# A change to a kernel

A Trainium2 kernel in raw Bass. Each change is traced through the code before it is run; then its result is given, and at the end why.

## The inputs

From the reference program:

~~~python
D_MODEL = 1024
BATCH = 1
SEQ = 512
DEPTH = 2
DEC_BATCH = 1
DEC_SEQ = 64
PAST_LEN = 1024
CHUNK = 64
Q_BLOCK = 128
N_HEADS = 8
QK_NOPE = 64
QK_ROPE = 32
QK_HEAD = QK_NOPE + QK_ROPE
V_HEAD = 64
Q_LORA = 256
KV_LORA = 128
ROPE_THETA = 10000.0
ATTN_WIDTH = N_HEADS * V_HEAD
GMLP_GROUPS = 8
GMLP_GROUP_DIM = 64
GMLP_WIDTH = GMLP_GROUPS * GMLP_GROUP_DIM
GMLP_CHUNK = 128
MIX_WIDTH = ATTN_WIDTH + GMLP_WIDTH
IN_COLS = Q_LORA + KV_LORA + QK_ROPE + 2 * GMLP_WIDTH
SPLITS = (Q_LORA, Q_LORA + KV_LORA, Q_LORA + KV_LORA + QK_ROPE,
          Q_LORA + KV_LORA + QK_ROPE + GMLP_WIDTH)
D_FF = ((-(-8 * D_MODEL // 3) + 255) // 256) * 256
EPS = 1e-6
NEG_INF = -1e30
kernel_name = 'hybrid_mla_gmlp_stream_step'
_drawn_inputs = setup_inputs
def setup_inputs(seed: int = 0) -> dict:
    key = jax.random.key(seed)
    ks = jax.random.split(key, 26)
    def nrm(k, shape, scale):
        return scale * jax.random.normal(k, shape, jnp.float32)
    def gain(k, shape):
        return 1.0 + 0.02 * jax.random.normal(k, shape, jnp.float32)
    return {
        'x_prompt': nrm(ks[0], (BATCH, SEQ, D_MODEL), 1.0),
        'x_sample': nrm(ks[1], (DEC_BATCH, DEC_SEQ, D_MODEL), 1.0),
        'cache_ckv': nrm(ks[2], (DEPTH, DEC_BATCH, PAST_LEN, KV_LORA), 1.0),
        'cache_krope': nrm(ks[3], (DEPTH, DEC_BATCH, PAST_LEN, QK_ROPE), 1.0),
        'g_mix': gain(ks[4], (DEPTH, D_MODEL)),
        'w_in': nrm(ks[5], (DEPTH, D_MODEL, IN_COLS), D_MODEL ** -0.5),
        'g_q_lora': gain(ks[6], (DEPTH, Q_LORA)),
        'w_q_up': nrm(ks[7], (DEPTH, Q_LORA, N_HEADS * QK_HEAD), Q_LORA ** -0.5),
        'g_qn': gain(ks[8], (DEPTH, QK_NOPE)),
        'g_qr': gain(ks[9], (DEPTH, QK_ROPE)),
        'g_kv_lora': gain(ks[10], (DEPTH, KV_LORA)),
        'g_kr': gain(ks[11], (DEPTH, QK_ROPE)),
        'w_kv_up': nrm(ks[12], (DEPTH, KV_LORA, N_HEADS * (QK_NOPE + V_HEAD)), KV_LORA ** -0.5),
        'g_kn': gain(ks[13], (DEPTH, QK_NOPE)),
        'gm_ln_g': gain(ks[14], (DEPTH, GMLP_GROUPS, GMLP_GROUP_DIM)),
        'gm_ln_b': nrm(ks[15], (DEPTH, GMLP_GROUPS, GMLP_GROUP_DIM), 0.02),
        'gm_w_s': nrm(ks[16], (DEPTH, GMLP_GROUPS, GMLP_CHUNK, GMLP_CHUNK), GMLP_CHUNK ** -0.5),
        'gm_b_s': 1.0 + nrm(ks[17], (DEPTH, GMLP_GROUPS, GMLP_CHUNK), 0.1),
        'g_out_att': gain(ks[18], (DEPTH, N_HEADS, V_HEAD)),
        'g_out_gm': gain(ks[19], (DEPTH, GMLP_GROUPS, GMLP_GROUP_DIM)),
        'w_o': nrm(ks[20], (DEPTH, MIX_WIDTH, D_MODEL), MIX_WIDTH ** -0.5),
        'g_ffn': gain(ks[21], (DEPTH, D_MODEL)),
        'w_gate': nrm(ks[22], (DEPTH, D_MODEL, D_FF), D_MODEL ** -0.5),
        'w_up': nrm(ks[23], (DEPTH, D_MODEL, D_FF), D_MODEL ** -0.5),
        'w_down': nrm(ks[24], (DEPTH, D_FF, D_MODEL), D_FF ** -0.5),
    }
def setup_inputs(seed=0):
    import zlib
    import numpy as np
    out = dict(_drawn_inputs(seed))
    spreads = {}
    factors = {'g_q_lora': 3.794,
     'g_qn': 3.848,
     'g_qr': 8.0,
     'g_kr': 2.697,
     'g_kn': 4.231,
     'gm_ln_g': 2.796,
     'gm_ln_b': 2.779,
     'g_out_att': 3.657,
     'g_out_gm': 3.891,
     'g_ffn': 3.585}
    for name, (base, spread) in spreads.items():
        noise = np.random.default_rng([zlib.crc32(name.encode()), seed]).standard_normal(out[name].shape)
        drawn = base * np.exp(spread * noise) if base else spread * noise
        out[name] = __import__('jax').numpy.asarray(drawn.astype(out[name].dtype))
    for name, factor in factors.items():
        out[name] = (out[name] * factor).astype(out[name].dtype)
    return out
~~~

## The kernel

This version passes the check below. Parts that the changes do not touch are left out, as marked.

~~~python
from contextlib import ExitStack
import numpy as np
import concourse.bass as bass
from concourse import mybir
D_MODEL, SEQ, DEC, DEPTH, PAST = 1024, 512, 64, 2, 1024
HEADS, NOPE, ROPE, VDIM = 8, 64, 32, 64
QK = NOPE + ROPE
Q_LORA, KV_LORA = 256, 128
GROUPS, GDIM = 8, 64
WIDTH = GROUPS * GDIM
D_FF = 2816
CHUNK = 64
EPS = 1e-6
SCALE = float(QK) ** -0.5
NEG_INF = -1e30
THETA = 10000.0
P = 128
TOK = SEQ + DEC
HALF = TOK // 2
KT = D_MODEL // P
TILE_AT = [0, 128, 256, 384, TOK - P]
NT = len(TILE_AT)
PT_ = SEQ // P
CACHE_TILES = PAST // P
S_KEYS = PAST + DEC
ALL_KEYS = S_KEYS + SEQ
KV_KR = KV_LORA + ROPE
BLOCK = 2048
# ... lines 29 to 37 left out
G_MIX, G_FFN, G_QL, G_BS, G_OUT = 0, 16, 32, 36, 52
G_QN, G_KN = 68, 70
G_BS_S = 72
G_ROWS = 88
class Unit:
    def __init__(self, n, done, before, freed):
        self.n, self.bank, self.done, self.before, self.freed = n, n % 8, done, before, freed
class Ring:
# ... lines 46 to 49 left out
    def add(self, sem, with_last=False):
        if not with_last:
            self.values[sem] = self.values.get(sem, 0) + 1
        self.done += 1
        u = Unit(len(self.units), self.done, self.before(), (sem, self.values[sem]))
        self.units.append(u)
        return u
    def skip(self):
        self.units.append(Unit(len(self.units), self.done, None, self.before()))
    def repeat(self, first, times):
        body = self.units[first:]
        size = len(body)
        sem = body[0].freed[0]
        assert size % 8 == 0 and all(u.freed[0] == sem for u in body)
        per = len({u.freed[1] for u in body})
        for t in range(1, times):
            for u in body:
                self.units.append(Unit(len(self.units), u.done + size * t, self.before(),
                                       (sem, u.freed[1] + per * t)))
        self.done += size * (times - 1)
        self.values[sem] += per * (times - 1)
        for j, u in enumerate(body):
            steady = self.units[first + size + j].before
            u.before = (sem, steady[1] - per)
# ... lines 74 to 96 left out
S_TILES, P_TILES = prep_tiles()
PREPS = len(S_TILES) + len(P_TILES)
SPREADS = CACHE_TILES + PT_
S_SPANS = [(0, 512), (512, 512), (1024, 64)]
S_TRANS = [(0, 4), (4, 4), (8, 1)]
HEAD_PAIRS = HEADS // 2
# ... lines 103 to 120 stand in the diff
        L["q"] = [[ring.add("qlat_out") for _ in range(2)] for _ in range(2)]
        slots.used(w[0], L["q"][-1][-1])
        L["ss1"] = ring.add("sumsq_out")
        L["kv"] = [ring.add("kv_out") for _ in range(NT)]
# ... lines 125 to 154 left out
        for n in range(HEAD_PAIRS + 2):
# ... lines 156 to 159 left out
            if 1 <= n <= HEAD_PAIRS:
                steps[n - 1]["t"] = [ring.add("pt_dve"), ring.add("pt_act"), ring.add("pt_dve")]
            if n >= 2:
                steps[n - 2]["o"] = ring.add("o_out")
        prep(L["p_preps"], P_TILES, range(2, len(P_TILES) + 2))
# ... lines 165 to 177 stand in the diff
            ring.skip()
        L["wo"] = [[ring.add("wo_added", with_last=h > 0) for h in range(2)] for _ in range(KT)]
        for j, n in enumerate(L["w_o"]):
            slots.used(n, L["wo"][2 * j + 1][1])
# ... lines 182 to 189 left out
        def down_units(n):
            out = [[ring.add("ffn_out", with_last=h > 0) for h in range(2)] for _ in range(KT)]
            slots.used(n, out[-1][1])
            return out
        L["ffn_in"] = [slots.load() for _ in range(2)]
# ... lines 195 to 202 stand in the diff
        L["body"] = [(pair_units(n[3 * s]), down_units(n[3 * s + 1]), pair_units(n[3 * s + 2]))
                     for s in range(2)]
        size, per = L["body_size"], L["body_per"] = ring.repeat(first, BODIES)
# ... lines 206 to 208 left out
        L["last_u"] = [ring.units[u[0].n + size * (BODIES - 1)] for u in L["body"][1][2]]
        L["last_slot"] = slots.load()
        L["last"] = down_units(L["last_slot"])
        plan.append(L)
# ... lines 213 to 219 stand in the diff
        def place(name, shape, dtype, at):
            size = 4 * int(np.prod(shape[1:]))
            place_at[name] = (at, at + size)
            assert at % 32 == 0 and at + size <= nc.sbuf_top, (name, at, size)
            return nc.alloc_sbuf_tensor_at(name, shape, dtype, offset=at)
        at = -(-nc.sbuf_base // 32) * 32
# ... lines 226 to 255 left out
        rb = place("rb", [P, TOK], F32, at + 4 * TOK)
        at += 8 * TOK
        ug = place("ug", [P, NT, WIDTH], F32, at)
# ... lines 259 to 279 left out
        wide_g = place("wide_g", [P, NT * WIDTH], F32, at - 24 * HEADS * QK)
        wide_o = place("wide_o", [P, 2, WIDTH], F32, at - 24 * HEADS * QK + 4 * NT * WIDTH)
        p_sb = place("p_sb", [P, 2, S_KEYS], F32, at)
# ... lines 283 to 302 left out
        gT = place("gT", [P, G_ROWS], F32, at)
        at += 4 * G_ROWS
        gq = place("gq", [P, 8], F32, at)
        at += 32
        ident = place("ident", [P, P], F32, at)
        g_in = place("g_in", [P, P], F32, at + 512)
# ... lines 309 to 319 left out
        r_tok = place("r_tok", [P, 8], F32, at)
        at += 32
        r_q = place("r_q", [P, 8], F32, at)
# ... lines 323 to 330 stand in the diff
        at += 64
        ps = sems.enter_context(nc.psum_tensor("ps", [P, 8, 512], F32))
        S = {}
        def sem(name):
            S[name] = sems.enter_context(nc.semaphore(name))
            return S[name]
        full = sem("full")
# ... lines 338 to 344 stand in the diff
        hi_split, lo_split = sem("hi_split"), sem("lo_split")
        gq_ready = sem("gq_ready")
        hs_hi_done, hs_lo_done = sem("hs_hi_done"), sem("hs_lo_done")
        squared, summed = sem("squared"), sem("summed")
        ms_ready, rs_ready = sem("ms_ready"), sem("rs_ready")
        r_ready, rq_ready = sem("r_ready"), sem("rq_ready")
        ckv_normed, kr_turned = sem("ckv_normed"), sem("kr_turned")
        v_centred, v_squared, vn_done = sem("v_centred"), sem("v_squared"), sem("vn_done")
        sq_free, tile_normed, kr_spread = sem("sq_free"), sem("tile_normed"), sem("kr_spread")
        nm_ready, wsT_masked = sem("nm_ready"), sem("wsT_masked")
        gm_squared, gm_normed = sem("gm_squared"), sem("gm_normed")
        o_squared, o_normed = sem("o_squared"), sem("o_normed")
        m_hi, m_lo = sem("m_hi"), sem("m_lo")
        silu_done, gate_done = sem("silu_done"), sem("gate_done")
        act_hi_done, act_lo_done = sem("act_hi_done"), sem("act_lo_done")
        dve_chain, pool_chain = sem("dve_chain"), sem("pool_chain")
        rows_stored, v_stored, y_stored = sem("rows_stored"), sem("v_stored"), sem("y_stored")
        def bank(u, rows=slice(0, P), cols=512):
            return ps[rows, u.bank, 0:cols]
# ... lines 364 to 376 left out
        def emptied(eng, u):
            eng.wait_ge(S[u.freed[0]], u.freed[1])
        def filled(eng, u):
            eng.wait_ge(full, u.done)
        block = sems.enter_context(nc.Block())
        @block.sync
        def _(sp):
# ... lines 384 to 395 left out
            def small(l):
                if l:
                    sp.wait_ge(m_lo, l)
                loads = [(ws_in[:, :, :], a["gm_w_s"][l].rearrange("g i j -> i g j")),
# ... lines 400 to 453 left out
        def _(pool):
# ... lines 455 to 487 left out
            for l, L in enumerate(plan):
# ... lines 489 to 513 left out
                def prep(t):
# ... lines 515 to 519 left out
                    if tile != CACHE_TILES:
                        if seq >= 4:
                            filled(pool, L["preps"][seq - 4]["turn"][1])
                        src = cache_kr[:, tile, :] if tile < CACHE_TILES else kr_n[:, tile - CACHE_TILES - 1, :]
# ... lines 524 to 552 left out
                def scale_gate(no, f):
                    pool.wait_ge(silu_done, no)
                    pool.tensor_tensor(gate[:, f, :], gate[:, f, :], rb[:, :], ALU.mult).then_inc(gate_done, 1)
# ... lines 556 to 572 left out
        def _(act):
            def w_high(n, size=BLOCK):
                k = slots.raw[n]
                act.wait_ge(raw_loaded[n % 2], 16 * (n // 2 + 1))
                if k >= 2:
                    filled(act, slots.last[raw_of[k - 2]])
                act.activation(w_hi[:, k % 2, 0:size], raw[:, n % 2, 0:size], ACT.Copy).then_inc(hi_split, 1)
            act.wait_ge(g_zeroed, 1)
            loads = [(row, slice(0, P), a[name].rearrange("l (k p) -> (l k) p", p=P))
                     for row, name in ((G_MIX, "g_mix"), (G_FFN, "g_ffn"), (G_QL, "g_q_lora"))]
            loads.append((G_BS, slice(0, P), a["gm_b_s"].rearrange("l g i -> (l g) i")))
            loads.append((G_BS_S, slice(DEC, P), a["gm_b_s"][:, :, 0:DEC].rearrange("l g i -> (l g) i")))
            for l in range(DEPTH):
# ... lines 586 to 598 stand in the diff
                               ACT.Copy).then_inc(S["x_turned_act"], 1)
            def high_part(k, gcol):
                act.activation(hs_hi[:, k, :], xT[:, k, :], ACT.Copy, scale=gT[:, gcol + k:gcol + k + 1]
                               ).then_inc(hs_hi_done, 1)
            def square(m, k):
                if k >= 2:
# ... lines 605 to 613 stand in the diff
                    if l:
                        emptied(act, plan[l - 1]["last"][k][0])
                    high_part(k, G_MIX + KT * l)
                    square(2 * l, k)
                w_high(L["w_in"][1], KT * KV_KR)
                def prep_first(t):
                    seq, tile = t["seq"], t["tile"]
                    if seq >= 2 or l:
                        act.wait_ge(sq_free, PREPS * l + seq - 1)
# ... lines 623 to 626 left out
                    if t["what"] == "q":
                        if seq == 0:
                            act.wait_ge(rq_ready, l + 1)
                        elif L["preps"][seq - 2]["what"] == "q":
                            act.wait_ge(tile_normed, PREPS * l + seq - 1)
                        for e, u in enumerate(t["up"]):
                            filled(act, u)
                            src = bank(u, cols=4 * QK).rearrange("p (h c) -> p h c", c=QK)
                            act.activation(sq[:, seq % 2, 4 * e:4 * e + 4, :], src, ACT.Square,
                                           scale=r_q[:, tile:tile + 1])
                            act.activation(tm[:, seq % 4, 4 * e:4 * e + 4, :], src, ACT.Copy,
                                           scale=r_q[:, tile:tile + 1]).then_inc(S["qz_out"], 1)
                        return
                    uk, uv = t["up"]
                    rows = slice(0, key_tile(tile)[1])
                    src = bank(uk, rows).rearrange("p (h c) -> p h c", c=NOPE)
                    filled(act, uk)
                    act.activation(sq[rows, seq % 2, :, 0:NOPE], src, ACT.Square)
                    act.activation(tm[rows, seq % 4, :, 0:NOPE], src, ACT.Copy).then_inc(S["k_out"], 1)
                    filled(act, uv)
                    dst = v_s[rows, tile, :] if tile <= CACHE_TILES else v_p[:, tile - CACHE_TILES - 1, :]
                    act.activation(dst, bank(uv, rows), ACT.Copy).then_inc(S["v_out"], 1)
                def prep_turned(t):
                    tile, u = t["tile"], t["turn"][1]
                    filled(act, u)
                    src = ps[0:QK, u.bank, :].rearrange("p (h c) -> p h c", h=4)
                    if t["what"] == "q":
                        act.wait_ge(gq_ready, 2)
                        scale = gq[0:QK, l:l + 1]
                        if tile == PT_:
                            dst, src = qT_s[:, 4:8, :], src[:, :, DEC:P]
                        else:
                            dst = qT_p[:, 4:8, tile * P:(tile + 1) * P]
                    else:
                        scale = 1.0
                        c, w = key_tile(tile)
                        src = src[:, :, 0:w]
# ... lines 664 to 673 left out
                for m in range(2):
                    for h in range(2):
                        u = L["q"][m][h]
                        filled(act, u)
                        cols = slice(h * HALF, (h + 1) * HALF)
                        act.activation(gate[:, m, cols], bank(u, cols=HALF), ACT.Square)
                        act.activation(qlatT[:, m, cols], bank(u, cols=HALF), ACT.Copy,
                                       scale=gT[:, G_QL + 2 * l + m:G_QL + 2 * l + m + 1]).then_inc(S["qlat_out"], 1)
# ... lines 682 to 684 left out
                for j, (name, dst) in enumerate((("v0", gv), ("v1", gv), ("u0", ug), ("u1", ug))):
# ... lines 686 to 690 left out
                    for t in range(NT):
                        u = L[name][t]
                        filled(act, u)
                        act.activation(dst[:, t, (j % 2) * COLS:(j % 2 + 1) * COLS], bank(u, cols=COLS),
                                       ACT.Gelu_apprx_tanh, scale=r_tok[:, t:t + 1]).then_inc(S["gelu_out"], 1)
# ... lines 696 to 714 left out
                def sample_pt(n):
# ... lines 716 to 719 left out
                    act.activation(pT[:, n % 2, 4:8, :], bank(u).rearrange("p (j c) -> p j c", j=4),
                                   ACT.Copy).then_inc(S["pt_act"], 1)
                for n, st in enumerate(L["s_steps"]):
                    act.wait_ge(nm_ready, STEPS * l + n + 1)
# ... lines 724 to 742 stand in the diff
                    else:
                        last = max(m for m, step in enumerate(P_STEPS) if step[0] == g - 1)
                        emptied(act, L["p_steps"][last]["o"])
# ... lines 746 to 750 left out
                def prompt_pt(m):
                    if m % 2:
                        return
                    i, _, nh = P_STEPS[m]
                    u = L["p_steps"][m]["t"]
                    filled(act, u)
                    if m >= 2:
                        filled(act, L["p_steps"][m - 2]["o"])
                    w = nh * (i + 1)
                    act.activation(pT[:, 0, 0:w, :], bank(u, cols=w * P).rearrange("p (j c) -> p j c", j=w),
                                   ACT.Copy).then_inc(S["pt_act"], 1)
                for m, (i, _, nh) in enumerate(P_STEPS):
                    st = L["p_steps"][m]
                    act.wait_ge(nm_ready, STEPS * l + HEAD_PAIRS + m + 1)
                    if m >= 2:
                        filled(act, L["p_steps"][m - 2]["t"])
# ... lines 767 to 779 stand in the diff
                    if k == KT:
                        emptied(act, L["mt"][KT])
                        act.activation(hs_hi[:, :, SEQ:TOK], ms_sb[:, :, :], ACT.Copy).then_inc(m_hi, 1)
# ... lines 783 to 786 left out
                    act.activation(hs_hi[:, k, 0:SEQ], bank(u), ACT.Copy, scale=gT[:, g:g + 1]).then_inc(m_hi, 1)
# ... lines 788 to 806 left out
                with act.Fori(0, BODIES) as i:
                    def high(n):
                        k = slots.raw[n]
                        act.wait_ge(raw_loaded[n % 2], i * 48 + 16 * (n // 2 + 1))
                        act.wait_ge(full, i * size + (slots.last[raw_of[k - 2] + 6].done - size))
# ... lines 812 to 824 left out
            for t in range(NT):
                u = y_units[t][1]
                rows = slice(0, P if t < PT_ else DEC)
                filled(act, u)
                act.activation(x_tm[rows, t, WIDTH:2 * WIDTH], bank(u, rows), ACT.Copy).then_inc(S["y_act"], 1)
        @block.vector
        def _(dve):
# ... lines 832 to 836 left out
            def root(l, name, n, rows, scale, ins_in=None):
                src = ms[rows, 0:n] if ins_in is None else ins_in
                dve.tensor_scalar(ms[rows, 0:n], src, scale, EPS, ALU.mult, ALU.add).then_inc(ms_ready, 1)
                dve.wait_ge(rs_ready, root_no(l, name))
            def low(dst, src, gain, hi):
# ... lines 842 to 859 stand in the diff
            def r_by_token(l, name, u, no):
                filled(dve, u)
                dve.tensor_scalar(ms[:, 0:NT], bank(u, cols=NT), 1.0 / D_MODEL, EPS, ALU.mult, ALU.add
# ... lines 863 to 866 left out
                dve.tensor_copy(r_tok[:, 0:NT], rs[:, 0:NT]).then_inc(r_ready, 1)
                dve.wait_ge(r_ready, no)
            for l, L in enumerate(plan):
# ... lines 870 to 888 left out
                dve.wait_ge(layer_loaded, 16 * SMALL * (l + 1))
# ... lines 890 to 935 left out
                def prep_asked(t):
# ... lines 937 to 948 left out
                    rows = slice(0, key_tile(tile)[1])
# ... lines 950 to 958 left out
                def prep_normed(t):
                    seq, tile = t["seq"], t["tile"]
                    nope, rope = prep_cols(t)
                    rows = slice(0, P if t["what"] == "q" else key_tile(tile)[1])
# ... lines 963 to 978 left out
                def prep_turned(t):
                    tile, u = t["tile"], t["turn"][0]
                    filled(dve, u)
                    src = ps[0:QK, u.bank, :].rearrange("p (h c) -> p h c", h=4)
                    if t["what"] == "q":
                        if tile == PT_:
                            dst, src = qT_s[:, 0:4, :], src[:, :, DEC:P]
# ... lines 986 to 988 left out
                    else:
                        c, w = key_tile(tile)
                        src = src[:, :, 0:w]
# ... lines 992 to 1002 left out
                def v_affine(n):
                    row = {3: 0, 6: 1}.get(n)
# ... lines 1005 to 1031 left out
                for n in range(HEAD_PAIRS + 2):
                    if n >= HEAD_PAIRS:
                        preps_run(L["p_preps"], [n - HEAD_PAIRS])
                    if n < HEAD_PAIRS:
                        st = L["s_steps"][n]
                        for e, ((c, w), u) in enumerate(zip(S_SPANS, st["s"])):
                            filled(dve, u)
# ... lines 1039 to 1045 stand in the diff
                            u = L["s_steps"][m]["t"][j]
                            filled(dve, u)
                            if m >= 2 and not j:
                                filled(dve, L["s_steps"][m - 2]["o"])
                            first, count = S_TRANS[j]
                            rows = slice(0, P if j < 2 else DEC)
                            dve.tensor_copy(pT[rows, m % 2, first:first + count, :],
                                            bank(u, rows, count * P).rearrange("p (j c) -> p j c", j=count)
                                            ).then_inc(S["pt_dve"], 1)
                    if n >= 2:
# ... lines 1056 to 1061 left out
                        dve.tensor_scalar(o_s[:, m, :], bank(u, cols=VDIM), linv[:, m % 2, 0:1], None, ALU.mult
                                          ).then_inc(S["o_out"], 1)
# ... lines 1064 to 1074 left out
                    dve.tensor_tensor(o, o, rs[:, part_cols(g)].unsqueeze(2).to_broadcast([P, n, VDIM]), ALU.mult
                                      ).then_inc(o_normed, 1)
                def gm_asked():
                    dve.wait_ge(gm_squared, l + 1)
# ... lines 1079 to 1085 stand in the diff
                        w = (i + 1) * P
                        sc = ps[:, u.bank, 0:nh * w].rearrange("p (h c) -> p h c", h=nh)
                        filled(dve, u)
# ... lines 1089 to 1097 stand in the diff
                        if m >= 2:
                            filled(dve, L["p_steps"][m - 2]["o"])
# ... lines 1100 to 1107 stand in the diff
                        u = L["p_steps"][m]["o"]
                        filled(dve, u)
                        c = i * WIDTH + h0 * VDIM
                        dve.tensor_tensor(o_tm[:, c:c + nh * VDIM].rearrange("p (h d) -> p h d", h=nh),
                                          bank(u, cols=nh * VDIM).rearrange("p (h d) -> p h d", h=nh),
                                          linv[:, m % 2, 0:nh].unsqueeze(2).to_broadcast([P, nh, VDIM]), ALU.mult
                                          ).then_inc(S["o_out"], 1)
# ... lines 1115 to 1122 left out
                for j, k in enumerate(MERGED):
# ... lines 1124 to 1136 left out
                    low(hs_lo[:, k, 0:SEQ], bank(u), gT[:, g:g + 1], hs_hi[:, k, 0:SEQ]).then_inc(S["merged_out"], 1)
# ... lines 1138 to 1147 left out
                dve.tensor_copy(rb[:, 0:SEQ], bank(L["rb"][0])).then_inc(S["rb_out"], 1)
                filled(dve, L["rb"][1])
                dve.tensor_copy(rb[:, SEQ:TOK], ps[:, L["rb"][1].bank, DEC:P]).then_inc(S["rb_out"], 1)
# ... lines 1151 to 1163 left out
                def down(units, off, first=0):
                    for m, u in enumerate(units):
                        dve.wait_ge(full, off[0] + u[1].done)
# ... lines 1167 to 1188 left out
            for t in range(NT):
                u = y_units[t][0]
                rows = slice(0, P if t < PT_ else DEC)
                filled(dve, u)
                dve.tensor_copy(x_tm[rows, t, 0:WIDTH], bank(u, rows)).then_inc(S["y_dve"], 1)
        @block.tensor
        def _(pe):
            def free(u):
                if u.before:
                    pe.wait_ge(S[u.before[0]], u.before[1])
            def split_ready(n):
                pe.wait_ge(lo_split, slots.raw[n] + 1)
# ... lines 1201 to 1209 stand in the diff
                    for j in range(4):
                        c = (4 * e + j) * P
                        if t < PT_:
                            ins = turn(ps[:, u.bank, j * P:(j + 1) * P], x_tm[:, t, c:c + P], P)
                        else:
# ... lines 1215 to 1220 stand in the diff
                for k in range(KT):
                    w = slice(k * cols, (k + 1) * cols)
                    x_hi, x_lo = hs_hi[:, k, c:c + P], hs_lo[:, k, c:c + P]
# ... lines 1224 to 1228 left out
            def by_feature(units, k_w, at, step, count, x_hi, x_lo, ready=None, order=None):
                order = order or range(count)
                for k in order:
# ... lines 1232 to 1236 left out
                    for h, u in enumerate(units):
                        cols = slice(h * HALF, (h + 1) * HALF)
                        pe.matmul(bank(u, cols=HALF), hi, x_hi[:, k, cols], start=first, stop=False)
                        pe.matmul(bank(u, cols=HALF), hi, x_lo[:, k, cols], start=False, stop=False)
                    for h, u in enumerate(units):
                        cols = slice(h * HALF, (h + 1) * HALF)
                        ins = pe.matmul(bank(u, cols=HALF), lo, x_hi[:, k, cols], start=False, stop=last)
                        if last:
                            ins.then_inc(full, 1)
            def sums_by_token(u, tiles, dst_cols=1):
# ... lines 1247 to 1251 left out
                ins.then_inc(full, 1)
            for l, L in enumerate(plan):
# ... lines 1254 to 1259 left out
                for m in range(2):
                    for u in L["q"][m]:
                        free(u)
                    by_feature(L["q"][m], slots.raw[L["w_in"][0]] % 2, m * P, COLS, KT, hs_hi, hs_lo,
                               ready=lambda k: pe.wait_ge(hs_lo_done, 2 * l * KT + k + 1))
# ... lines 1265 to 1356 left out
                for n in range(HEAD_PAIRS + 2):
                    if n >= HEAD_PAIRS:
                        preps_run(L["p_preps"], [n - HEAD_PAIRS])
                    if n < HEAD_PAIRS:
                        for (c, w), u in zip(S_SPANS, L["s_steps"][n]["s"]):
# ... lines 1362 to 1365 left out
                            ins.then_inc(full, 1)
                    if 1 <= n <= HEAD_PAIRS:
                        m = n - 1
                        emptied(pe, L["s_steps"][m]["s"][-1])
                        for (first, count), u in zip(S_TRANS, L["s_steps"][m]["t"]):
# ... lines 1371 to 1375 left out
                            ins.then_inc(full, 1)
                    if n >= 2:
# ... lines 1378 to 1389 left out
                                                start=(j == 0), stop=(j == CACHE_TILES))
                        ins.then_inc(full, 1)
                preps_run(L["p_preps"], range(2, len(P_TILES) + 2))
# ... lines 1393 to 1399 stand in the diff
                        w = (i + 1) * P
                        free(u)
                        for e in range(nh):
# ... lines 1403 to 1410 stand in the diff
                        free(u)
# ... lines 1412 to 1419 stand in the diff
                        free(u)
                        for e in range(nh):
                            for j in range(i + 1):
# ... lines 1423 to 1425 left out
                        ins.then_inc(full, 1)
                pe.wait_ge(gm_normed, l + 1)
                for k in MERGED:
# ... lines 1429 to 1432 left out
                    elif k == KT:
# ... lines 1434 to 1443 left out
                        ins.then_inc(full, 1)
                        continue
                    for t in range(PT_):
                        src = o_tm[:, t * WIDTH + k * P:t * WIDTH + (k + 1) * P] if k < 4 else ug[:, t, (k - 4) * P:(k - 3) * P]
                        ins = turn(ps[:, u.bank, t * P:(t + 1) * P], src, P)
                    ins.then_inc(full, 1)
                pe.wait_ge(m_lo, l + 1)
                for j, n in enumerate(L["w_o"]):
                    split_ready(n)
                    for e in range(2):
                        units = L["wo"][2 * j + e]
                        for u in units:
                            free(u)
                        by_feature(units, slots.raw[n] % 2, e * P, COLS, KT, hs_hi, hs_lo, order=MERGED[1:],
                                   ready=None if j or e else lambda k: emptied(pe, L["mt"][k]))
# ... lines 1459 to 1481 stand in the diff
                    for u in L["u0f"][f]:
                        free(u)
                    by_feature(L["u0f"][f], slots.raw[n] % 2, f * P, COLS, KT, hs_hi, hs_lo)
# ... lines 1485 to 1487 left out
                with pe.Fori(0, BODIES) as i:
                    for s in range(2):
                        for j, groups in enumerate(L["body"][s]):
                            n = n0 + 3 * s + j
                            pe.wait_ge(lo_split, i * 6 + (slots.raw[n] + 1))
# ... lines 1493 to 1508 left out
            for t in range(NT):
                w = P if t < PT_ else DEC
                for e, u in enumerate(y_units[t]):
# ... lines 1512 to 1514 left out
                    ins.then_inc(full, 1)
# ... lines 1516 to 1533 left out
~~~

## The check

Each version is built for the chip and then run in the instruction-level simulator with its race detector on. The run must end, and the outputs must be finite and agree with the reference within bounds. A version can fail by a data race, a semaphore race, a deadlock, NaN or inf, wrong values, a read of memory that it has not written, or a refusal by the build. The simulator fills memory that was never written with NaN and refuses most reads of bytes that still belong to an earlier tile.

## Change 1, to the kernel above

~~~diff
--- before.py
+++ after.py
@@ -103,18 +103,20 @@
 P_STEPS = [(i, h, n) for i, n in ((0, 4), (1, 2), (2, 1), (3, 1)) for h in range(0, HEADS, n)]
 STEPS = HEAD_PAIRS + len(P_STEPS)
 O_PARTS = [(PT_ * WIDTH, HEAD_PAIRS)] + [(i * WIDTH, HEADS) for i in range(PT_)]
-O_SQUARED, O_ASKED, O_APPLIED = (0, 4, 8, 16), (0, 5, 9, 17), (4, 11, 13, 20)
-GM_ASKED = 2
+O_SQUARED, O_ASKED, O_APPLIED = (1, 5, 9, 17), (1, 6, 10, 18), (4, 12, 14, 21)
+GM_ASKED = 3
 MERGED = [KT, 4, 5, 6, 7, 0, 1, 2, 3]
-SMALL, GAIN_LOADS = 8, 11
+SMALL, EARLY_GAINS, LATE_GAINS = 8, 3, 8
 ROOTS = (["r1", "kv", "q", "ln"] + [f"b{n}" for n in range(PREPS)]
          + ["o0", "gm", "o1", "o2", "o3", "o4", "r2"])
 def root_no(l, name):
     return l * len(ROOTS) + ROOTS.index(name) + 1
 def build_plan():
     ring, slots, plan = Ring(), Slots(), []
-    gains = ring.add("gains_turned")
-    xt = [[ring.add("x_turned_dve"), ring.add("x_turned_act")] for _ in range(NT)]
+    xt = [[ring.add("x_turned_dve"), ring.add("x_turned_act")] for _ in range(PT_)]
+    gains = [ring.add("gains_turned")]
+    xt.append([ring.add("x_turned_dve"), ring.add("x_turned_act")])
+    gains.append(ring.add("gains_turned"))
     for l in range(DEPTH):
         L = {}
         L["w_in"] = w = [slots.load() for _ in range(6)]
@@ -165,13 +167,13 @@
         slots.used(L["wq"], L["p_preps"][-3]["up"][1])
         slots.used(L["wkv"], L["p_preps"][-1]["up"][1])
         L["p_steps"] = steps = [{} for _ in P_STEPS]
-        for n in range(len(P_STEPS) + 2):
+        for n in range(len(P_STEPS) + 3):
             if n < len(P_STEPS):
                 steps[n]["s"] = ring.add("s_exp")
-            if 1 <= n <= len(P_STEPS):
-                steps[n - 1]["t"] = ring.add("pt_act" if (n - 1) % 2 == 0 else "pt_dve")
-            if n >= 2:
-                steps[n - 2]["o"] = ring.add("o_out")
+            if 2 <= n < len(P_STEPS) + 2:
+                steps[n - 2]["t"] = ring.add("pt_act" if n % 2 == 0 else "pt_dve")
+            if n >= 3:
+                steps[n - 3]["o"] = ring.add("o_out")
         L["mt"] = {k: ring.add("merged_out") for k in MERGED}
         L["w_o"] = [slots.load() for _ in range(4)]
         if len(ring.units) % 2:
@@ -195,8 +197,8 @@
         def sums():
             L["ss2"] = ring.add("sumsq_out")
             ring.skip()
+            L["rb"] = [ring.add("rb_out") for _ in range(2)]
         L["g0"] = pair_units(L["ffn_in"][0], between=sums)
-        L["rb"] = [ring.add("rb_out") for _ in range(2)]
         L["u0f"] = pair_units(L["ffn_in"][1])
         first = len(ring.units)
         L["body_slots"] = n = [slots.load() for _ in range(6)]
@@ -213,7 +215,7 @@
     y = [[ring.add("y_dve"), ring.add("y_act")] for _ in range(NT)]
     return ring, slots, gains, xt, plan, y
 def trunk(nc, a, out):
-    ring, slots, gains_unit, xt_units, plan, y_units = build_plan()
+    ring, slots, gains_units, xt_units, plan, y_units = build_plan()
     sems = ExitStack()
     with sems:
         place_at = {}
@@ -323,8 +325,8 @@
         at += 32
         mx = place("mx", [P, 8], F32, at)
         at += 32
-        nm = place("nm", [P, 2, 8], F32, at)
-        at += 64
+        nm = place("nm", [P, 4, 8], F32, at)
+        at += 128
         lsum = place("lsum", [P, 4, 8], F32, at)
         at += 128
         linv = place("linv", [P, 2, 8], F32, at)
@@ -338,7 +340,7 @@
         for name in ring.values:
             sem(name)
         g_zeroed, ident_ready, const_ready = sem("g_zeroed"), sem("ident_ready"), sem("const_ready")
-        gains_loaded, trig_loaded = sem("gains_loaded"), sem("trig_loaded")
+        gains_loaded, trig_loaded = [sem("early_gains_loaded"), sem("late_gains_loaded")], sem("trig_loaded")
         x_loaded = [sem(f"x_loaded{t}") for t in range(NT)]
         raw_loaded = [sem(f"raw_loaded{s}") for s in range(2)]
         layer_loaded = sem("layer_loaded")
@@ -586,13 +588,15 @@
                 for j, name in enumerate(("g_out_att", "g_out_gm")):
                     loads.append((G_OUT + 8 * l + 4 * j, slice(0, P), a[name][l].rearrange("(k e) d -> k (e d)", e=2)))
             loads += [(G_QN, slice(0, NOPE), a["g_qn"]), (G_KN, slice(0, NOPE), a["g_kn"])]
-            assert len(loads) == GAIN_LOADS
-            for row, cols, src in loads:
-                act.dma_start(g_in[row:row + src.shape[0], cols], src).then_inc(gains_loaded, 16)
+            assert len(loads) == EARLY_GAINS + LATE_GAINS
+            for j, (row, cols, src) in enumerate(loads):
+                act.dma_start(g_in[row:row + src.shape[0], cols], src).then_inc(gains_loaded[j >= EARLY_GAINS], 16)
             for t, c in enumerate(TILE_AT):
                 act.dma_start(trig[:, t, :], a["trig"][c:c + P, :]).then_inc(trig_loaded, 16)
             for t in range(NT):
                 u = xt_units[t][1]
+                if t == PT_:
+                    w_high(plan[0]["w_in"][0])
                 filled(act, u)
                 w = P if t < PT_ else DEC
                 act.activation(xT[:, 4:8, t * P:t * P + w], bank(u).rearrange("p (k c) -> p k c", k=4)[:, :, 0:w],
@@ -605,9 +609,10 @@
                     act.wait_ge(summed, m * KT + k - 1)
                 act.activation(gate[:, k % 2, :], xT[:, k, :], ACT.Square).then_inc(squared, 1)
             for l, L in enumerate(plan):
-                w_high(L["w_in"][0])
+                if l:
+                    w_high(L["w_in"][0])
                 if l == 0:
-                    emptied(act, gains_unit)
+                    emptied(act, gains_units[0])
                     emptied(act, xt_units[-1][0])
                     emptied(act, xt_units[-1][1])
                 for k in range(KT):
@@ -724,19 +729,19 @@
                     if n >= 2:
                         filled(act, L["s_steps"][n - 2]["t"][-1])
                     for e, ((c, w), u) in enumerate(zip(S_SPANS, st["s"])):
-                        act.activation(p_sb[:, n % 2, c:c + w], bank(u, cols=w), ACT.Exp, bias=nm[:, n % 2, 0:1],
+                        act.activation(p_sb[:, n % 2, c:c + w], bank(u, cols=w), ACT.Exp, bias=nm[:, n % 4, 0:1],
                                        scale=SCALE, accum_out=lsum[:, n % 4, e:e + 1]).then_inc(S["s_exp"], 1)
                     if n >= 1:
                         sample_pt(n - 1)
                 preps_run(L["p_preps"], [0])
                 sample_pt(HEAD_PAIRS - 1)
                 preps_run(L["p_preps"], range(1, len(P_TILES) + 2))
-                w_high(L["w_o"][0])
-                w_high(L["w_o"][1])
-                filled(act, L["p_preps"][-1]["turn"][1])
-                act.wait_ge(tile_normed, PREPS * (l + 1))
-                emptied(act, L["mix"][-1])
-                act.activation(wide_g[:, :], ug[:, :, :].rearrange("p t c -> p (t c)"), ACT.Square).then_inc(gm_squared, 1)
+                def gm_square():
+                    filled(act, L["p_preps"][-1]["turn"][1])
+                    act.wait_ge(tile_normed, PREPS * (l + 1))
+                    emptied(act, L["mix"][-1])
+                    act.activation(wide_g[:, :], ug[:, :, :].rearrange("p t c -> p (t c)"), ACT.Square
+                                   ).then_inc(gm_squared, 1)
                 def part_square(g):
                     if g == 0:
                         emptied(act, L["s_steps"][-1]["o"])
@@ -767,13 +772,18 @@
                     w = (i + 1) * P
                     for e in range(nh):
                         ins = act.activation(p_sb[:, m % 2, e * w:(e + 1) * w], ps[:, st["s"].bank, e * w:(e + 1) * w],
-                                             ACT.Exp, bias=nm[:, m % 2, e:e + 1], scale=SCALE,
+                                             ACT.Exp, bias=nm[:, m % 4, e:e + 1], scale=SCALE,
                                              accum_out=lsum[:, m % 4, e:e + 1])
                     ins.then_inc(S["s_exp"], 1)
-                    if m >= 1:
-                        prompt_pt(m - 1)
+                    if m >= 2:
+                        prompt_pt(m - 2)
+                    if m == 0:
+                        gm_square()
                     if m in O_SQUARED:
                         part_square(O_SQUARED.index(m))
+                    if m in (7, 11):
+                        w_high(L["w_o"][m > 7])
+                prompt_pt(len(P_STEPS) - 2)
                 prompt_pt(len(P_STEPS) - 1)
                 part_square(PT_)
                 for k in MERGED:
@@ -842,18 +852,23 @@
                 return dve.scalar_tensor_tensor(out=dst, in0=src, scalar=gain, in1=hi.bitcast(F32), op0=ALU.mult,
                                                 op1=ALU.subtract)
             ALL = slice(0, P)
-            filled(dve, gains_unit)
-            dve.tensor_copy(gT[:, :], bank(gains_unit, cols=G_ROWS)).then_inc(S["gains_turned"], 1)
-            emptied(dve, gains_unit)
-            dve.wait_ge(const_ready, 1)
-            dve.tensor_tensor(gq[0:NOPE, 0:DEPTH], gT[0:NOPE, G_QN:G_QN + DEPTH], gT[0:NOPE, G_KN:G_KN + DEPTH],
-                              ALU.mult).then_inc(gq_ready, 2)
+            def gains(j, c0, c1):
+                u = gains_units[j]
+                filled(dve, u)
+                dve.tensor_copy(gT[:, c0:c1], bank(u)[:, c0:c1]).then_inc(S["gains_turned"], 1)
             for t in range(NT):
                 u = xt_units[t][0]
+                if t == PT_:
+                    gains(0, 0, G_BS)
                 filled(dve, u)
                 w = P if t < PT_ else DEC
                 dve.tensor_copy(xT[:, 0:4, t * P:t * P + w], bank(u).rearrange("p (k c) -> p k c", k=4)[:, :, 0:w]
                                 ).then_inc(S["x_turned_dve"], 1)
+            gains(1, G_BS, G_ROWS)
+            emptied(dve, gains_units[1])
+            dve.wait_ge(const_ready, 1)
+            dve.tensor_tensor(gq[0:NOPE, 0:DEPTH], gT[0:NOPE, G_QN:G_QN + DEPTH], gT[0:NOPE, G_KN:G_KN + DEPTH],
+                              ALU.mult).then_inc(gq_ready, 2)
             def low_part(m, k, gcol):
                 dve.wait_ge(hs_hi_done, m * KT + k + 1)
                 low(hs_lo[:, k, :], xT[:, k, :], gT[:, gcol + k:gcol + k + 1], hs_hi[:, k, :]).then_inc(hs_lo_done, 1)
@@ -1039,7 +1054,7 @@
                             ins = dve.tensor_reduce(mx[:, e:e + 1], bank(u, cols=w), AX.X, ALU.max)
                         link(ins)
                         link(dve.tensor_reduce(mx[:, 3:4], mx[:, 0:3], AX.X, ALU.max))
-                        dve.tensor_scalar(nm[:, n % 2, 0:1], mx[:, 3:4], -SCALE, None, ALU.mult).then_inc(nm_ready, 1)
+                        dve.tensor_scalar(nm[:, n % 4, 0:1], mx[:, 3:4], -SCALE, None, ALU.mult).then_inc(nm_ready, 1)
                     if 1 <= n <= HEAD_PAIRS:
                         m = n - 1
                         for j in (0, 2):
@@ -1079,7 +1094,7 @@
                     n = NT * GROUPS
                     link(dve.tensor_reduce(ms[:, 0:n], wide_g[:, :].rearrange("p (n d) -> p n d", d=GDIM), AX.X, ALU.add))
                     dve.tensor_scalar(ms[:, 0:n], ms[:, 0:n], 1.0 / GDIM, EPS, ALU.mult, ALU.add).then_inc(ms_ready, 1)
-                for n in range(len(P_STEPS) + 2):
+                for n in range(len(P_STEPS) + 3):
                     if n < len(P_STEPS):
                         i, _, nh = P_STEPS[n]
                         u = L["p_steps"][n]["s"]
@@ -1089,9 +1104,9 @@
                         link(dve.memset(ps[0:CHUNK, u.bank, 0:nh * w].rearrange("p (h c) -> p h c", h=nh)[:, :, w - CHUNK:w],
                                         NEG_INF))
                         link(dve.tensor_reduce(mx[:, 0:nh], sc, AX.X, ALU.max))
-                        dve.tensor_scalar(nm[:, n % 2, 0:nh], mx[:, 0:nh], -SCALE, None, ALU.mult).then_inc(nm_ready, 1)
-                    if 1 <= n <= len(P_STEPS) and (n - 1) % 2:
-                        m = n - 1
+                        dve.tensor_scalar(nm[:, n % 4, 0:nh], mx[:, 0:nh], -SCALE, None, ALU.mult).then_inc(nm_ready, 1)
+                    if 2 <= n < len(P_STEPS) + 2 and n % 2:
+                        m = n - 2
                         i, _, nh = P_STEPS[m]
                         u = L["p_steps"][m]["t"]
                         filled(dve, u)
@@ -1100,8 +1115,8 @@
                         w = nh * (i + 1)
                         dve.tensor_copy(pT[:, 1, 0:w, :], bank(u, cols=w * P).rearrange("p (j c) -> p j c", j=w)
                                         ).then_inc(S["pt_dve"], 1)
-                    if n >= 2:
-                        m = n - 2
+                    if n >= 3:
+                        m = n - 3
                         i, h0, nh = P_STEPS[m]
                         emptied(dve, L["p_steps"][m]["s"])
                         link(dve.reciprocal(linv[:, m % 2, 0:nh], lsum[:, m % 4, 0:nh]))
@@ -1201,9 +1216,13 @@
             def turn(dst, src, n):
                 return pe.transpose(dst, src, ident[0:n, 0:n])
             pe.wait_ge(ident_ready, 1)
-            pe.wait_ge(gains_loaded, 16 * GAIN_LOADS)
-            turn(bank(gains_unit, cols=P), g_in[:, :], P).then_inc(full, 1)
+            def gains(j, rows, loads):
+                pe.wait_ge(g_zeroed, 1)
+                pe.wait_ge(gains_loaded[j], 16 * loads)
+                turn(bank(gains_units[j], cols=rows), g_in[0:rows, :], rows).then_inc(full, 1)
             for t in range(NT):
+                if t == PT_:
+                    gains(0, G_BS, EARLY_GAINS)
                 pe.wait_ge(x_loaded[t], 16)
                 for e, u in enumerate(xt_units[t]):
                     free(u)
@@ -1215,6 +1234,7 @@
                             ins = pe.transpose(ps[:, u.bank, j * P:j * P + DEC], x_tm[DEC:P, t, c:c + P],
                                                ident[DEC:P, DEC:P])
                     ins.then_inc(full, 1)
+            gains(1, P, LATE_GAINS)
             pe.wait_ge(const_ready, 1)
             def by_token(u, t, k_w, n, cols):
                 c = TILE_AT[t]
@@ -1393,7 +1413,7 @@
                 emptied(pe, L["p_preps"][-1]["turn"][0])
                 emptied(pe, L["p_preps"][-1]["turn"][1])
                 emptied(pe, L["p_preps"][-1]["up"][1])
-                for n in range(len(P_STEPS) + 2):
+                for n in range(len(P_STEPS) + 3):
                     if n < len(P_STEPS):
                         i, h0, nh = P_STEPS[n]
                         u = L["p_steps"][n]["s"]
@@ -1403,8 +1423,8 @@
                             ins = pe.matmul(ps[:, u.bank, e * w:(e + 1) * w], qT_p[:, h0 + e, i * P:(i + 1) * P],
                                             kT_p[:, h0 + e, 0:w], start=True, stop=True)
                         ins.then_inc(full, 1)
-                    if 1 <= n <= len(P_STEPS):
-                        m = n - 1
+                    if 2 <= n < len(P_STEPS) + 2:
+                        m = n - 2
                         i, h0, nh = P_STEPS[m]
                         emptied(pe, L["p_steps"][m]["s"])
                         u = L["p_steps"][m]["t"]
@@ -1412,8 +1432,8 @@
                         for e in range(nh * (i + 1)):
                             ins = turn(ps[:, u.bank, e * P:(e + 1) * P], p_sb[:, m % 2, e * P:(e + 1) * P], P)
                         ins.then_inc(full, 1)
-                    if n >= 2:
-                        m = n - 2
+                    if n >= 3:
+                        m = n - 3
                         i, h0, nh = P_STEPS[m]
                         emptied(pe, L["p_steps"][m]["t"])
                         u = L["p_steps"][m]["o"]
@@ -1459,23 +1479,27 @@
                 def gate_or_up(pair, k_w):
                     for f in range(2):
                         by_feature(pair[f], k_w, f * P, COLS, KT, hs_hi, hs_lo)
+                def r_along_columns(k):
+                    if k != KT // 2 + 1:
+                        return
+                    pe.wait_ge(r_ready, 2 * l + 2)
+                    for j, u in enumerate(L["rb"]):
+                        free(u)
+                        for t in (range(PT_) if j == 0 else [PT_]):
+                            ins = pe.matmul(ps[:, u.bank, (t % PT_) * P:(t % PT_ + 1) * P],
+                                            r_tok[:, t:t + 1].to_broadcast([P, P]), ident[:, :], start=True, stop=True)
+                        ins.then_inc(full, 1)
                 n = L["ffn_in"][0]
                 split_ready(n)
                 for f in range(2):
                     for u in L["g0"][f]:
                         free(u)
                     by_feature(L["g0"][f], slots.raw[n] % 2, f * P, COLS, KT, hs_hi, hs_lo,
-                               ready=lambda k: pe.wait_ge(hs_lo_done, (2 * l + 1) * KT + k + 1))
+                               ready=r_along_columns if f else
+                               lambda k: pe.wait_ge(hs_lo_done, (2 * l + 1) * KT + k + 1))
                     if f == 0:
                         pe.wait_ge(summed, (2 * l + 2) * KT)
                         sums_by_token(L["ss2"], [sumsq])
-                pe.wait_ge(r_ready, 2 * l + 2)
-                for j, u in enumerate(L["rb"]):
-                    free(u)
-                    for t in (range(PT_) if j == 0 else [PT_]):
-                        ins = pe.matmul(ps[:, u.bank, (t % PT_) * P:(t % PT_ + 1) * P],
-                                        r_tok[:, t:t + 1].to_broadcast([P, P]), ident[:, :], start=True, stop=True)
-                    ins.then_inc(full, 1)
                 n = L["ffn_in"][1]
                 split_ready(n)
                 for f in range(2):
~~~

### Trace

1. The diff in order.
   - Constants: `O_SQUARED`, `O_ASKED`, `O_APPLIED` and `GM_ASKED` shift, and the gain loads split 3 + 8.
   - `build_plan`: one gains unit becomes two. Four `xt` pairs come first, then gains[0], the fifth pair and gains[1].
   - Prompt pipeline: s[n], t[n-2], o[n-3] instead of t[n-1], o[n-2].
   - The `rb` units move between the halves of `g0`.
   - `nm` grows from 2 to 4 slots (+64 bytes per partition), and `gains_loaded` becomes two semaphores.
   - ACT: the first `w_high` moves before tile 4, `gm_square` goes to m=0, and the `w_o` splits go to m=7 and m=11.
   - DVE: `gains(j, c0, c1)` is called before tile 4 and after the tiles.
   - PE: `gains(j, rows, loads)` at the same places, the deeper loop, and `r_along_columns` at k=5.

2. Prompt loop counts. `P_STEPS` has 2+4+8+8 = 22 entries. PE runs n=0..24: t for n=2..23 gives m=0..21, and o for n=3..24 gives m=0..21. The plan uses the same bounds and the same s, t, o order, so the `full` counts match. ACT calls `prompt_pt(0..19)` inside its loop, then 20 and 21. DVE takes odd n, hence odd m. The parity is the same everywhere.

3. Can `nm` or `lsum` be overwritten early? At DVE trip n=7, `nm[3]` is rewritten; its last reader is exp 3. Trip 6 ran `emptied(dve, L["p_steps"][3]["s"])`, so that reader is finished. `lsum[3]` is rewritten by exp 7 after `nm_ready` for step 7. That follows trip 6's linked reciprocal of `lsum[3]`. Both fit four slots exactly.

4. `p_sb` and `pT`. Exp m waits `filled(... [m - 2]["t"])`. PE issues t[m-2] in trip m after s[m], and of the exps it needs only exp m-2. The copy of t[m] waits for o[m-2], which PE issues in trip m+1, before t[m] in trip m+2. No cycle forms. In steady state s[n] reuses the bank of t[n-5], t[n-2] that of o[n-6], and o[n-3] that of s[n-2]. The three `free(u)` calls remain.

5. Norm parts. `part_square(1)` at m=5 needs o[1], done in DVE trip 4. Part 2 at m=9 needs o[5], done in trip 8, and part 3 at m=17 needs o[13], done in trip 16. DVE asks at 6, 10 and 18, after the squares. The gm square at m=0 precedes the ask at 3. All are reachable.

6. Could the `w_o` splits at m=7 and m=11 stall another engine? `w_high(L["w_o"][m > 7])` picks 0 and then 1, so the `hi_split` order is kept. The instructions that wait on these increments, and the order of GpSimd's work around them, are in lines left out. The printed lines show no cycle, and nothing is claimed further.

7. `rb` inside `g0`. `ready(k)` fires the two matmul groups at k=5 of f=1. They are planned before the f=1 units, and those units increment `full` only at the last k, so the counts agree. Their banks differ from the open accumulation's banks. Their `start=True` clears bits only in their own bank (the Trainium skill's PSUM page: the zero region is one 2 KiB bank). The dropped `hs_lo_done` waits for f=1 were all met during f=0. `r_ready` derives from `ss2`, already issued.

8. Gain columns. The first part covers `gT` 0..35: `G_MIX`, `G_FFN`, `G_QL`. `high_part(k, G_MIX + KT * l)` in layer 0 needs columns 0..7, covered by `emptied(act, gains_units[0])`. The transpose of `g_in[0:36, :]` uses a 36-row identity and fills columns 0..35 of the bank, exactly what DVE copies. The second transpose fills 0..127 and DVE copies 36..87. The contents are right.

9. Banks of the gain units. `bank = n % 8`. Units 0..7 are the pairs of tiles 0..3. Unit 8 is gains[0], in bank 0. Units 9 and 10 are tile 4, in banks 1 and 2. Unit 11 is gains[1], in bank 3. Before the change the gains unit was number 0, whose bank had no earlier user. Bank 0 now belongs first to `xt_units[0][0]`, which DVE reads with `tensor_copy(xT[:, 0:4, ...])` and releases with `x_turned_dve` = 1.

10. Does PE wait for that release? The new helper is printed whole: `pe.wait_ge(g_zeroed, 1)`, `pe.wait_ge(gains_loaded[j], 16 * loads)`, then `turn(bank(gains_units[j], ...))`. There is no `free(u)`. The `free(u)` calls for units 0..7 have no earlier unit to wait on. The other waits PE has passed are `ident_ready` and `x_loaded[0..3]`: setup and input loads. None follows DVE's read of bank 0. Nothing orders PE's overwrite of bank 0 after that read.

11. Could DVE's order help? DVE reads tile 0 before `gains(0, 0, G_BS)`, but that constrains DVE only, and PE does not wait for DVE here. `plan` stores the needed wait in `before`, and it is unused.

12. gains[1], bank 3: the earlier user is unit 3, `xt_units[1][1]`, read by ACT and released at `x_turned_act` = 2. Tile 4's `free` calls cover units 1 and 2, that is `x_turned_act` 1 and `x_turned_dve` 2. `gains_loaded[1]` comes from DMAs that ACT issued before its copies, so it proves nothing about them. This is a second unordered overwrite. The PSUM page also says a TensorE write and a VectorE or ScalarE read of one bank and quadrant at once raise `PSUM_COLLISION`, and the hardware does not arbitrate.

13. Weighing. The deep pipeline and the `rb` move close on their waits. The gain transposes overwrite banks 0 and 3 with no wait on the engines that read them, in the kernel's first phase and whatever the timing. Actual timing may keep the accesses apart, so values could stay right, but the missing order is what a race detector reports. The hidden `w_o` consumers are a lesser risk of deadlock. The forecast is a data race on bank 0, from `gains(0, G_BS, EARLY_GAINS)` on PE against DVE's copy of tile 0.

Verdict before the run: it fails with a data race (chance of passing: 10 in 100).

### Result

The version failed with a data race.

~~~text
PsumBankConflict: PSUM bank conflict (core 0): PE WRITE(ps) and the earlier DVE READ(ps) both use PSUM bank 0, partitions 0-31, and nothing orders them: the earlier instruction is DVE instruction #1 and engine PE is only synchronized with DVE instructions through #0.
Prior Instruction I-2014 : DVE TensorCopy wait:S[full]>=1 out=[dt.float32@xT_49_set:[[4608, 128], [576, 4], [1, 128]]] in=[dt.float32@ps_set:[[4096, 128], [1, 512]]]  update:S[x_turned_dve]++1
Current Instruction I-3933 :  PE Matmult wait:S[early_gains_loaded]>=48 out=[dt.float32@ps_set:[[4096, 128], [1, 36]]] in=[dt.float32@ident_97_set:[[128, 36], [1, 36]], dt.float32@g_in_98_set:[[128, 36], [1, 128]]] start_tensor_calc=True stop_tensor_calc=True is_transpose=True tile_size=(64, 128) tile_position=(0, 0)  update:S[full]++1
~~~

## Trying a fix

Steps 9, 10 and 12 found this fault. The PE Matmult waiting for `early_gains_loaded` at 48 is `gains(0, G_BS, EARLY_GAINS)`, unit 8 in bank 0; DVE instruction #1 is the tile 0 copy. The helper lacks `free(u)`, which also leaves bank 3 unordered for `gains(1, P, LATE_GAINS)`.

~~~diff
--- before.py
+++ after.py
@@ -1220,4 +1220,5 @@
                 pe.wait_ge(g_zeroed, 1)
                 pe.wait_ge(gains_loaded[j], 16 * loads)
+                free(gains_units[j])
                 turn(bank(gains_units[j], cols=rows), g_in[0:rows, :], rows).then_inc(full, 1)
             for t in range(NT):
~~~

`free` makes PE wait for `x_turned_dve` 1 before bank 0 and `x_turned_act` 2 before bank 3. Both releases need only transposes of tiles 0 and 1, already issued, and ACT's early `w_high` precedes only tile 4, so no cycle forms. The remaining risk is a second fault that this early stop hid, in the deeper prompt pipeline, the `w_o` splits at m=7 and m=11 with their unprinted consumers, or the moved `rb` units. That risk is moderate. Chance of passing: 77 in 100.

The patched version passed the check.

The run confirms that, with the release waits in place, no other fault appears in the check; the patched version was not run on a chip. The patch cures the fault for both gain units, though bank 3's conflict was never reported by itself. It gives up only PE's freedom to overwrite those banks early, and no part of the change. The forecast's reading that `free` waits for `x_turned_dve` 1 and `x_turned_act` 2 rests on the left-out body of `before()`.

## Why change 1 failed

The rule is in the message: two engines' uses of one PSUM bank in the same 32 partitions must be ordered. Before the change the gains unit was number 0, with no earlier user, so its writer needed no release. The Trainium skill's PSUM page adds that an overlapping TensorE write and VectorE read of one bank and quadrant raise `PSUM_COLLISION`, and the reader mostly gets wrong data. A write before the read would destroy part of tile 0's transpose. A run on a chip could thus give wrong values.

The trace in hindsight. The forecast of the trace was right. Step 10 decided it, by listing every wait PE had passed and finding no `free(u)` in the helper. The recounts in steps 2, 4 and 9 hold: 22 steps and 25 trips, reuse of t[n-5], o[n-6] and s[n-2], and units 8 and 11 in banks 0 and 3. Steps 10 to 12 infer what `before()` stores from left-out lines, and step 7 relies on the unseen `pair_units`. Step 11 names the wrong holder of the wait: `build_plan` returns the gain units beside `plan`, and the wait is in the `before` of each such `Unit`. The pass settles, for the check, the doubt in step 6 about the `w_o` splits. Step 12's second fault, bank 3 against ACT's read of unit 3, is not named by the message; the patched version orders it too, since the added line serves both calls.

To carry over. When a change moves a PSUM unit from the start of a bank ring to a place after the ring has wrapped, recount its bank and check that its writer is ordered after the previous user's last access, by a wait of its own or by one that its engine has already passed.
